# A change to a kernel

A Trainium2 kernel in raw Bass. Each change is traced through the code before it is run; then its result is given, and at the end why.

## The inputs

From the reference program:

~~~python
D_MODEL = 1024
BATCH = 1
SEQ = 2048
DEPTH = 1
CHUNK = 64
MIX_WIDTH = D_MODEL
ATTN_WIDTH = MIX_WIDTH // 2
SGU_WIDTH = MIX_WIDTH - ATTN_WIDTH
HEAD_DIM = 64
N_HEADS = ATTN_WIDTH // HEAD_DIM
KV_HEADS = 2
GQA_GROUP = N_HEADS // KV_HEADS
WINDOW = 128
WINDOW_CHUNKS = WINDOW // CHUNK
ROPE_THETA = 10000.0
SGU_BLOCK = 128
SGU_GROUPS = 4
SGU_GROUP_DIM = SGU_WIDTH // SGU_GROUPS
Q_DIM = N_HEADS * HEAD_DIM
KV_DIM = KV_HEADS * HEAD_DIM
IN_DIM = Q_DIM + 2 * KV_DIM + 2 * SGU_WIDTH
D_FF = int(math.ceil((8 * D_MODEL / 3) / 256) * 256)
NORM_EPS = 1e-6
NEG_INF = -1e30
kernel_name = "hymba_swa_sink_gmlp_sandwich_block"
_drawn_inputs = setup_inputs
def setup_inputs(seed: int = 0) -> dict:
    key = jax.random.key(seed)
    ks = jax.random.split(key, 18)
    f32 = jnp.float32
    def gain(k, n):
        return 1.0 + 0.05 * jax.random.normal(k, (DEPTH, n), f32)
    return {
        "x": jax.random.normal(ks[0], (BATCH, SEQ, D_MODEL), f32),
        "norm_mix_pre": gain(ks[1], D_MODEL),
        "norm_mix_post": gain(ks[2], D_MODEL),
        "w_in": jax.random.normal(ks[3], (DEPTH, D_MODEL, IN_DIM), f32) * D_MODEL ** -0.5,
        "attn_sinks": 0.5 * jax.random.normal(ks[4], (DEPTH, N_HEADS), f32),
        "sgu_ln_g": gain(ks[5], SGU_WIDTH),
        "sgu_ln_b": 0.02 * jax.random.normal(ks[6], (DEPTH, SGU_WIDTH), f32),
        "sgu_w": jax.random.normal(ks[7], (DEPTH, SGU_GROUPS, SGU_BLOCK, SGU_BLOCK), f32) * SGU_BLOCK ** -0.5,
        "sgu_b": 1.0 + 0.1 * jax.random.normal(ks[8], (DEPTH, SGU_GROUPS, SGU_BLOCK), f32),
        "norm_out_attn": gain(ks[9], ATTN_WIDTH),
        "norm_out_sgu": gain(ks[10], SGU_WIDTH),
        "w_out": jax.random.normal(ks[11], (DEPTH, MIX_WIDTH, D_MODEL), f32) * MIX_WIDTH ** -0.5,
        "norm_ffn_pre": gain(ks[12], D_MODEL),
        "norm_ffn_post": gain(ks[13], D_MODEL),
        "w_gate": jax.random.normal(ks[14], (DEPTH, D_MODEL, D_FF), f32) * D_MODEL ** -0.5,
        "w_up": jax.random.normal(ks[15], (DEPTH, D_MODEL, D_FF), f32) * D_MODEL ** -0.5,
        "w_down": jax.random.normal(ks[16], (DEPTH, D_FF, D_MODEL), f32) * D_FF ** -0.5,
    }
def setup_inputs(seed=0):
    import zlib
    import numpy as np
    out = dict(_drawn_inputs(seed))
    spreads = {}
    factors = {'attn_sinks': 8.0, 'sgu_ln_g': 3.015, 'sgu_ln_b': 7.019}
    for name, (base, spread) in spreads.items():
        noise = np.random.default_rng([zlib.crc32(name.encode()), seed]).standard_normal(out[name].shape)
        drawn = base * np.exp(spread * noise) if base else spread * noise
        out[name] = __import__('jax').numpy.asarray(drawn.astype(out[name].dtype))
    for name, factor in factors.items():
        out[name] = (out[name] * factor).astype(out[name].dtype)
    return out
~~~

## The kernel

This version passes the check below. Parts that the changes do not touch are left out, as marked.

~~~python
import numpy as np
import concourse.bass as bass
from concourse import mybir
F32 = mybir.dt.float32
F32R = mybir.dt.float32r
BF16 = mybir.dt.bfloat16
ALU = mybir.AluOpType
ACT = mybir.ActivationFunctionType
AX_X = mybir.AxisListType.X
P = 128
SEQ, D = 2048, 1024
KD = D // P
TILES = SEQ // P
HD, NH, KVH = 64, 8, 2
PAIRS = NH // KVH
AW = NH * HD
SW = 512
SG = SW // P
CH = 64
QKV = AW + 2 * KVH * HD
WIN = QKV + 2 * SW
DFF = 2816
BLK = 1024
NB = SEQ // BLK
BT = BLK // P
BP = BT // 2
GW = 256
NG = DFF // GW
GROUPS = NB * NG
HK = KD // 2
Q = HK * P
RAWS = 6
A11, A12, A22, L1, L2, L3, L4 = range(7)
B12, B22, B11, B21, R3, R1, R2, R4 = range(8)
UP_PRODUCTS = [(A11, B11), (L1, R1), (L2, R2), (L3, R3), (A12, B21), (L4, B22), (A22, R4)]
DOWN_PRODUCTS = [A11, L2, L3, A22, L1, L4, A12]
EPS = 1e-6
NEG = -1e30
def build_kernel(nc, x, x_t, w_in, w_out, w_gu, w_dn, gain_in, gain_out, post_mix, pre_ffn,
                 post_ffn, sinks, ln_g, ln_b, sgu_wt, sgu_bt, rope, out):
    mix_d = nc.dram_tensor("mix_d", (SEQ, D), F32).ap()
    x1_d = nc.dram_tensor("x1_d", (SEQ, D), F32).ap()
    h2_d = nc.dram_tensor("h2_d", (NB, P, BP, 7, Q), F32).ap()
    act_d = nc.dram_tensor("act_d", (NB, P, 7, BP, NG, P), F32).ap()
    KB = 1024
    START = 1152
    def at(name, kb, shape, dt=F32):
        return nc.alloc_sbuf_tensor_at(name, [P] + list(shape), dt, offset=START + int(kb * KB))
# ... lines 49 to 101 left out
    p1, p5, u2, u3 = (at(n, 188 + 2 * i, [512]) for i, n in enumerate(("p1", "p5", "u2", "u3")))
    v12, v21, v22 = (at(n, 196 + 2 * i, [512]) for i, n in enumerate(("v12", "v21", "v22")))
# ... lines 104 to 118 left out
    def small(name, *shape):
        t = at(name, place[0], shape)
        place[0] += (4 * int(np.prod(shape)) + 31) // 32 * 32 / KB
        return t
# ... lines 123 to 138 left out
    T0 = nc.alloc_psum_tensor("T0", [P, 512], F32)
    T1 = nc.alloc_psum_tensor("T1", [P, 512], F32)
    S = nc.alloc_psum_tensor("S", [P, 2, 512], F32)
    ZA = nc.alloc_psum_tensor("ZA", [P, 2, 512], F32)
    ZB = nc.alloc_psum_tensor("ZB", [P, 2, 512], F32)
    T = [T0, T1]
    M = [ZA, ZB]
    GU = [[T0[:, :], T1[:, :], ZA[:, 0, :], ZA[:, 1, :]], [ZB[:, 0, :], ZB[:, 1, :], S[:, 0, :], S[:, 1, :]]]
    DN = [T0[:, :], T1[:, :]]
    sem = nc.alloc_semaphore
    def pair(name):
        return [sem(f"{name}{i}") for i in range(2)]
# ... lines 151 to 172 left out
    y_done, x1_done, ssy_done, msy_ready = sem("y_done"), sem("x1_done"), sem("ssy_done"), sem("msy_ready")
# ... lines 174 to 178 left out
    tsum_done, t_hi_done, t_split = sem("tsum_done"), sem("t_hi_done"), sem("t_split")
    prod_done, pcopy_done = sem("prod_done"), sem("pcopy_done")
    u2_done, u3_done = sem("u2_done"), sem("u3_done")
    v22_done, v12_done, v21_done = sem("v22_done"), sem("v12_done"), sem("v21_done")
    th_done, sil_done, act_done, act_sums, act_out = sem("th_done"), sem("sil_done"), sem("act_done"), sem("act_sums"), sem("act_out")
# ... lines 184 to 192 left out
    def rows(t):
        return bass.ds(t * P, P)
    def flat(ap):
        return ap.rearrange("p a n -> p (a n)")
    def chunk(c):
        return slice(c * P, (c + 1) * P)
    def passed(e, name):
        e.sem_inc(name, 1)
    def final_tile(f):
        return 2 * f + 1 if f < TILES // 2 else 2 * f - TILES
    def add_x1(e, f):
        t = final_tile(f)
        e.wait_ge(x1r_in[f % 2], 16 * (f // 2 + 1))
        e.wait_ge(yf_done, f + 1)
        e.tensor_tensor(y[:, t, :], y[:, t, :], x1r[f % 2][:, :], ALU.add).then_inc(out_done, 1)
    def use_q(k):
        return 2 * k
    def use_p(k):
        return 2 * k + 1
    def over_tiles(e, body):
        body(0, 0, 0, 0, True)
        body(0, 1, 1, 0, True)
        with e.Fori(1, TILES // 2 - 1) as j:
            for par in range(2):
                body(j, par, 2, 0, True)
        body(TILES // 2 - 1, 0, 2, 0, False)
        body(TILES // 2 - 1, 1, 2, 1, False)
    def over_groups(e, body):
        for b in range(NB):
            body(b * NG, b, True, False)
            with e.Fori(1, NG - 1) as g:
                body(b * NG + g, b, False, False)
            body(b * NG + NG - 1, b, False, True)
    PIECES = [(c, wq_hi, wq_lo, slice(0, QKV)) for c in range(KD)] + \
             [(c, wg_hi, wg_lo, slice(QKV, WIN)) for c in range(KD)]
    def piece(i):
        c, hi, lo, w = PIECES[i]
        return c, w, wraw[i % RAWS][:, 0:w.stop - w.start], hi[:, c, :], lo[:, c, :]
    block = nc.Block()
    with block:
        @block.sync
        def _(e):
# ... lines 235 to 250 left out
            for m in (2, 3):
                e.wait_ge(ssx_done, m - 1)
                e.dma_start(xt[m % 2][:, :], x[m * P:(m + 1) * P, :]).then_inc(x_in[m % 2], 16)
            def tile(k, par, more, ahead=True):
                if more:
                    e.wait_ge(ssx_done, k + 3)
                    e.dma_start(xt[par][:, :], x[rows(k + 4), :]).then_inc(x_in[par], 16)
                if ahead:
                    e.wait_ge(zus_full, k + 1)
                    e.dma_start(hT_raw[par][:, :], x_t[bass.ds(k + 2, 1), :, :].rearrange("t p n -> (t p) n"))\
                        .then_inc(hT_in[par], 16)
                e.wait_ge(mix_done, 2 * k + 2)
                e.dma_start(mix_d[rows(k), :], mix[par][:, :]).then_inc(mix_out[par], 16)
            with e.Fori(0, TILES // 2 - 2) as j:
                for par in range(2):
                    tile(j * 2 + par, par, True)
            for k in range(TILES - 4, TILES - 2):
                tile(k, k % 2, False)
# ... lines 269 to 285 left out
            def load_mix(k, par):
                e.wait_ge(mixT_full, 2 * k - 2)
                e.dma_start(mixin[par][:, :], mix_d[rows(k), :]).then_inc(mix_in[par], 16)
            def h2_store(j):
                e.wait_ge(sums_done, 4 * j + 4)
                e.dma_start(h2_d[j // BP, :, j % BP, :, :], quarters[:, 1:8, :]).then_inc(h2_out, 16)
            def load_s(b, i):
                e.dma_start(s_raw[i][:, :, :], h2_d[b, :, :, UP_PRODUCTS[i][0], :]).then_inc(s_in[i], 16)
            def load_t(n):
                if n >= 2:
                    e.wait_ge(prod_done, 7 * n - 8)
                e.dma_start(t_raw[n % 2][:, 0:4, :], w_gu[n // 2 % NG, n % 2, :, :, :]).then_inc(t_in[n % 2], 16)
            def act_store(g):
                e.wait_ge(act_sums, 4 * g + 4)
                e.dma_start(act_d[g // NG, :, :, :, g % NG, :].rearrange("p s t n -> p (s t) n"),
                            ac[:, 1:8, :].rearrange("p s (t n) -> p (s t) n", n=P)).then_inc(act_out, 16)
            def tile2(k):
                j, par = k // 2, k % 2
                if k + 3 < TILES:
                    load_mix(k + 3, 1 - par)
                if k == TILES - 1:
                    e.wait_ge(mm2_full, TILES)
                    load_t(1)
                    load_s(0, 5)
                    load_s(0, 6)
                e.wait_ge(x1_done, k + 1)
                e.dma_start(x1_d[rows(k), :], xres[par][:, :]).then_inc(x1_out[par], 16)
                if k:
                    if k == TILES - 2:
                        e.wait_ge(wout_half, 1)
                        load_s(0, 3)
                        load_s(0, 4)
                    if par == 0:
                        h2_store(j - 1)
                    if k < TILES - 1:
                        e.wait_ge(h2n_done, k)
                        e.wait_ge(x1_out[1 - par], 16 * (j + par))
                        e.dma_start(xres[1 - par][:, :], x[rows(k + 1), :]).then_inc(xres_in[1 - par], 16)
# ... lines 324 to 353 left out
            def load_tb(i, kh, nh, c):
                e.dma_start(tb_raw[i % 2][:, half[c], :], w_dn[kh, nh, :, half[c], :]).then_inc(tb_in[i % 2 * 2 + c], 16)
            def load_sub(i, kh, nh, c):
                e.dma_start(tb_sub[i % 2][:, half[c], :], w_dn[kh, nh, :, half[c], :]).then_inc(tb_sub_in[c], 16)
            def load_sb(it):
                i, m = it // (TILES // 2), it % (TILES // 2)
                if it >= 2:
                    e.wait_ge(sb_split, it - 1)
                e.dma_start(sb_raw[it % 2][:, :, :], act_d[m // BP, :, DOWN_PRODUCTS[i], m % BP, :, :])\
                    .then_inc(sb_in[it % 2], 16)
            def load_x1(f):
                if f >= 2:
                    e.wait_ge(out_done, f - 1)
                e.dma_start(x1r[f % 2][:, :], x1_d[rows(final_tile(f)), :]).then_inc(x1r_in[f % 2], 16)
            def store_out(f):
                t = final_tile(f)
                e.wait_ge(out_done, f + 1)
                e.dma_start(out[rows(t), :], y[:, t, :]).then_inc(out_stored, 16)
# ... lines 372 to 425 left out
        def _(e):
# ... lines 427 to 435 left out
            def rstd_x(m, par):
                e.wait_ge(msx_ready, m + 1)
                e.tensor_tensor(rstdx[:, par:par + 1], msx[:, par:par + 1], mhalf[:, 0:1],
                                ALU.pow).then_inc(rstdx_ready, 1)
            def tile(j, par, before, last, ahead):
# ... lines 441 to 446 left out
                e.tensor_tensor(qrot[:, :].rearrange("p (i kv d) -> p kv i d", kv=KVH, d=HD),
                                ropeA[:, 0:AW].rearrange(qv, kv=KVH, d=HD),
                                ropeB[:, 0:AW].rearrange(qv, kv=KVH, d=HD), ALU.add).then_inc(rot_done, 1)
                e.tensor_tensor(krot[:, :], ropeA[:, AW:AW + P], ropeB[:, AW:AW + P],
                                ALU.add).then_inc(rot_done, 1)
                if not before:
                    e.wait_ge(consts, 16 * 7)
# ... lines 454 to 463 left out
                e.tensor_tensor(vn1[:, :], vhat[:, :], lng[:, :], ALU.mult).then_inc(vn1_done, 1)
                if before:
                    e.wait_ge(g_full, k)
                e.wait_ge(vn1_done, k + 1)
                e.tensor_tensor(vn[:, :], vn1[:, :], lnb[:, :], ALU.add).then_inc(vn_ready, 1)
                e.wait_ge(ms2_ready, k + 1)
                e.tensor_tensor(rs2[:, :], ms2[:, :], mhalf[:, 0:2], ALU.pow).then_inc(rs2_ready, 1)
            rstd_x(0, 0)
            rstd_x(1, 1)
            over_tiles(e, tile)
            def tile2(j, par, before, last, ahead):
                k = 2 * j + par
                e.wait_ge(msm_ready, k + 1)
                e.tensor_tensor(rstdm[:, par:par + 1], msm[:, par:par + 1], mhalf[:, 0:1],
                                ALU.pow).then_inc(rstdm_ready, 1)
                e.wait_ge(msy_ready, k + 1)
                e.tensor_tensor(rstdy[:, par:par + 1], msy[:, par:par + 1], mhalf[:, 0:1],
                                ALU.pow).then_inc(rstdy_ready, 1)
            def corner(n, g, u):
                e.wait_ge(pcopy_done, 2 * n + 2)
                e.wait_ge(u3_done, n + 1)
                if u:
                    e.wait_ge(sil_done, 4 * g + 1)
                elif not isinstance(g, int) or g:
                    e.wait_ge(act_done, 4 * g - 3)
                e.tensor_tensor(v22[:, :], u3[:, :], p5[:, :], ALU.add).then_inc(v22_done, 1)
            def group(g, b, first, last):
                for u in range(2):
                    corner(2 * g + u, g, u)
            tile2(0, 0, 0, 0, True)
            tile2(0, 1, 1, 0, True)
            with e.Fori(1, TILES // 2 - 2) as j:
                for par in range(2):
                    tile2(j, par, 2, 0, True)
            for par in range(2):
                tile2(TILES // 2 - 2, par, 2, 0, True)
            tile2(TILES // 2 - 1, 0, 2, 0, False)
            tile2(TILES // 2 - 1, 1, 2, 1, False)
            e.wait_ge(ssy_done, TILES)
            over_groups(e, group)
            for f in range(TILES):
                e.wait_ge(msf_ready, f + 1)
                if f >= 2:
                    e.wait_ge(yf_done, f - 1)
                e.tensor_tensor(rstdf[:, f % 2:f % 2 + 1], msf[:, f % 2:f % 2 + 1], mhalf[:, 0:1],
                                ALU.pow).then_inc(rstdf_ready, 1)
                if f < TILES - 1:
                    add_x1(e, f)
        @block.scalar
        def _(e):
            def stats_x(m, j, par):
                e.wait_ge(x_in[par], 16 * (j + 1))
                e.activation(squares1[:, :], xt[par][:, :], ACT.Square,
                             accum_out=ssx[:, par:par + 1]).then_inc(ssx_done, 1)
                e.wait_ge(ssx_done, m + 1)
                e.activation(msx[:, par:par + 1], ssx[:, par:par + 1], ACT.Copy, scale=1.0 / D,
                             bias=EPS).then_inc(msx_ready, 1)
            def h_hi(j, par):
                e.wait_ge(hT_in[par], 16 * j + 16)
                e.activation(hT_hi[par][:, :], hT_raw[par][:, :], ACT.Copy).then_inc(h_hi_done, 1)
# ... lines 524 to 566 left out
            def wout_hi_parts(first, end):
                if first == 0:
                    e.wait_ge(zqkv_full, TILES)
                else:
                    e.wait_ge(zus_full, TILES)
                e.wait_ge(consts, 16 * 7)
                for c in range(first, end):
                    e.wait_ge(wout_in[c], 16)
                    e.activation(wout_hi[:, c, :], wout_raw[c][:, :], ACT.Copy,
                                 scale=gcol_out[:, c:c + 1]).then_inc(wout_hi_done, 1)
            def mix_hi(k, par):
                for i in range(2):
                    e.wait_ge(mixT_full, 2 * k + i + 1)
                    e.activation(mixT_hi[par][:, i * 512:(i + 1) * 512], T[i][:, :], ACT.Copy).then_inc(mixT_hi_done, 1)
# ... lines 581 to 589 left out
            over_tiles(e, tile)
            def quarter_copies(k, j, odd, first=False):
                if not (odd or first):
                    e.wait_ge(h2_out, 16 * j)
                for i in range(2):
                    e.wait_ge(h2T_full, 2 * k + i + 1)
                    e.activation(quarters[:, (0, 3)[i] if odd else 1 + i, :], S[:, i, :], ACT.Copy)\
                        .then_inc(quarter_done, 1)
            def tile2(j, par, before, last, ahead, split=0):
                k = 2 * j + par
                if not last and before:
                    mix_hi(k + 1, 1 - par)
                if split == 4:
                    s_hi_part(0, 3)
                    s_hi_part(0, 4)
                if split == 1:
                    s_hi_part(0, 0)
                if split == 2:
                    s_hi_part(0, 1)
                    s_hi_part(0, 2)
                if split == 3:
                    t_hi_parts(0, 0)
                e.wait_ge(mm2_full, k + 1)
                e.activation(squares2[:, :], flat(M[par][:, :, :]), ACT.Square,
                             accum_out=ssm[:, par:par + 1]).then_inc(ssm_done, 1)
                e.wait_ge(ssm_done, k + 1)
                e.activation(msm[:, par:par + 1], ssm[:, par:par + 1], ACT.Copy, scale=1.0 / D,
                             bias=EPS).then_inc(msm_ready, 1)
                if before:
                    quarter_copies(k - 1, j, par == 0, before == 1)
                e.wait_ge(x1_done, k + 1)
                e.activation(squares2[:, :], xres[par][:, :], ACT.Square,
                             accum_out=ssy[:, par:par + 1]).then_inc(ssy_done, 1)
                e.wait_ge(ssy_done, k + 1)
                e.activation(msy[:, par:par + 1], ssy[:, par:par + 1], ACT.Copy, scale=1.0 / D,
                             bias=EPS).then_inc(msy_ready, 1)
            def s_hi_part(b, i):
                e.wait_ge(s_in[i], 16 * b + 16)
                e.activation(s_hi[i][:, :, :], s_raw[i][:, :, :], ACT.Copy).then_inc(s_hi_done, 1)
            def t_hi_parts(n, u):
                e.wait_ge(t_in[u], 8 * (n - u) + 16)
                if not isinstance(n, int) or n >= 2:
                    e.wait_ge(prod_done, 7 * n - 8)
                e.activation(t_hi[u][:, 0:3, :], t_raw[u][:, 1:4, :], ACT.Copy).then_inc(t_hi_done, 1)
                e.wait_ge(tsum_done, 4 * n + 2)
                e.activation(t_hi[u][:, 3:5, :], t_raw[u][:, 4:6, :], ACT.Copy).then_inc(t_hi_done, 1)
                e.wait_ge(tsum_done, 4 * n + 4)
                e.activation(t_hi[u][:, 5:7, :], t_raw[u][:, 6:8, :], ACT.Copy).then_inc(t_hi_done, 1)
            tile2(0, 0, 0, 0, True)
            tile2(0, 1, 1, 0, True)
            with e.Fori(1, TILES // 2 - 2) as j:
                for par in range(2):
                    tile2(j, par, 2, 0, True)
            for k in range(TILES - 4, TILES - 1):
                tile2(k // 2, k % 2, 2, 0, True, k - TILES + 5)
            tile2(TILES // 2 - 1, 1, 2, 1, False, 4)
            def copies(n, u):
                e.wait_ge(prod_done, 7 * n + 1)
                if not isinstance(n, int) or n:
                    e.wait_ge(u2_done, n)
                e.activation(p1[:, :], GU[u][0], ACT.Copy).then_inc(pcopy_done, 1)
                e.wait_ge(prod_done, 7 * n + 2)
                if not isinstance(n, int) or n:
                    e.wait_ge(v22_done, n)
                e.activation(p5[:, :], GU[u][1], ACT.Copy).then_inc(pcopy_done, 1)
            def tanh(i, src):
                e.activation(th[i][:, :], src, ACT.Tanh, scale=0.5).then_inc(th_done, 1)
            def group(g, b, first, last):
                n = 2 * g
                if first and b == 0:
                    e.wait_ge(h2n_done, TILES)
                if first and b:
                    for i in range(4, 7):
                        s_hi_part(b, i)
                copies(n, 0)
                if first and b == 0:
                    s_hi_part(0, 5)
                    s_hi_part(0, 6)
                    quarter_copies(TILES - 1, 0, True)
                    for p in range(2):
                        e.wait_ge(x1_out[p], 8 * TILES)
                t_hi_parts(n + 1, 1)
                e.wait_ge(v22_done, n + 1)
                if not (first and b == 0):
                    e.wait_ge(sil_done, 4 * g - 1)
                tanh(0, v22[:, :])
                e.wait_ge(prod_done, 7 * n + 5)
                if not (first and b == 0):
                    e.wait_ge(sil_done, 4 * g)
                tanh(1, GU[0][0])
                e.wait_ge(v12_done, n + 1)
                e.wait_ge(sil_done, 4 * g + 1)
                tanh(0, v12[:, :])
                e.wait_ge(v21_done, n + 1)
                e.wait_ge(sil_done, 4 * g + 2)
                tanh(1, v21[:, :])
                copies(n + 1, 1)
                if not (last and b + 1 == NB):
                    t_hi_parts(n + 2, 0)
                if last and b + 1 < NB:
                    for i in range(4):
                        s_hi_part(b + 1, i)
            over_groups(e, group)
            half = [slice(0, 6), slice(6, NG)]
            def tb_hi_part(i, c):
                e.activation(tb_hi[i % 2][:, half[c], :], tb_raw[i % 2][:, half[c], :], ACT.Copy).then_inc(tb_hi_done, 1)
            def sb_hi_part(it):
                e.wait_ge(sb_in[it % 2], 16 * (it // 2) + 16)
                if it >= 2:
                    e.wait_ge(dn_done, it - 1)
                e.activation(sb_hi[it % 2][:, :, :], sb_raw[it % 2][:, :, :], ACT.Copy).then_inc(sb_hi_done, 1)
            def squares(f):
                t, c = final_tile(f), slice(f % 2, f % 2 + 1)
                e.wait_ge(y_added, 33 + f if f < TILES // 2 else 41 + f)
                if f >= 2:
                    e.wait_ge(rstdf_ready, f - 1)
                e.activation(squares3[:, :], y[:, t, :], ACT.Square, accum_out=ssf[:, c]).then_inc(ssf_done, 1)
                e.wait_ge(ssf_done, f + 1)
                e.activation(msf[:, c], ssf[:, c], ACT.Copy, scale=1.0 / D, bias=EPS).then_inc(msf_ready, 1)
            def squares_half(c):
                e.wait_ge(y_added, 7 * TILES // 2 - 8 * c)
                e.activation(squares3[:, c * 512:(c + 1) * 512], y[:, TILES - 2, c * 512:(c + 1) * 512], ACT.Square,
                             accum_out=ssl[:, c:c + 1]).then_inc(ssl_done, 1)
# ... lines 713 to 719 left out
            for it in range(7 * TILES // 2):
# ... lines 721 to 725 left out
                if m in (5, 6 if i else 7) and i < 6:
                    c = m // 6
                    if i == 0:
                        e.wait_ge(tb_sum, 3 + 3 * c)
                    elif i < 4:
                        e.wait_ge(tb_sum, (8, 12, 14)[i - 1] - 1 + c)
                    else:
# ... lines 733 to 745 left out
        def _(e):
            def h_lo(m, par):
                e.wait_ge(h_hi_done, m + 1)
                e.tensor_tensor(hT_lo[par][:, :], hT_raw[par][:, :], hT_hi[par][:, :].bitcast(F32),
                                ALU.subtract).then_inc(h_split, 1)
            def rope_products(m, par):
                e.wait_ge(zqkv_full, m + 1)
                if not isinstance(m, int) or m:
                    e.wait_ge(rot_done, 2 * m)
                e.wait_ge(rstdx_ready, m + 1)
# ... lines 756 to 767 left out
            def tile(j, par, before, last, ahead):
# ... lines 769 to 782 left out
                if not before:
                    e.wait_ge(consts, 16 * 7)
                    e.tensor_scalar(first_q, first_q, pbias[0:CH, 0:1], None, ALU.add).then_inc(masked, 1)
                    e.wait_ge(masked, 1)
                e.tensor_reduce(mraw[:, :], S[:, :, :].rearrange("p a (h n) -> p (a h) n", n=P), AX_X,
# ... lines 788 to 799 left out
                e.wait_ge(mv_done, k + 1)
                e.tensor_scalar(varm[:, :], mv[:, 1:2], EPS, None, ALU.add).then_inc(var_ready, 1)
                if last:
                    wout_lo_parts(2, 3)
# ... lines 804 to 808 left out
                e.wait_ge(exp_done, 9 * k + 9)
                e.tensor_tensor(dtot[:, :], den[:, :], esink[:, :], ALU.add).then_inc(dtot_done, 1)
                e.wait_ge(dtot_done, k + 1)
                e.reciprocal(rden[:, :], dtot[:, :]).then_inc(rden_done, 1)
# ... lines 813 to 822 left out
                for g in range(SG):
                    ins = e.scalar_tensor_tensor(out=sB[:, chunk(g)], in0=S[:, 1, chunk(g)], scalar=sgub[:, g:g + 1],
                                                 in1=gel[:, chunk(g)], op0=ALU.add, op1=ALU.mult)
                ins.then_inc(sB_done, 1)
                e.wait_ge(pv_done, k + 1)
# ... lines 828 to 836 left out
            def wout_lo_parts(first, end):
                for c in range(first, end):
                    e.wait_ge(wout_hi_done, c + 1)
                    e.scalar_tensor_tensor(out=wout_lo[:, c, :], in0=wout_raw[c][:, :], scalar=gcol_out[:, c:c + 1],
                                           in1=wout_hi[:, c, :].bitcast(F32), op0=ALU.mult,
                                           op1=ALU.subtract).then_inc(wout_split, 1)
            def mix_lo(k, par):
                for i in range(2):
                    e.wait_ge(mixT_hi_done, 2 * k + i + 1)
                    half = slice(i * 512, (i + 1) * 512)
                    e.tensor_tensor(mixT_lo[par][:, half], T[i][:, :], mixT_hi[par][:, half].bitcast(F32),
                                    ALU.subtract).then_inc(mixT_split, 1)
# ... lines 849 to 862 left out
            def pair_sums(j):
                e.wait_ge(quarter_done, 4 * j + 4)
                q = quarters
                if not isinstance(j, int) or j:
                    e.wait_ge(h2_out, 16 * j)
                e.tensor_tensor(q[:, 4, :], q[:, 0, :], q[:, 3, :], ALU.add).then_inc(sums_done, 1)
                e.tensor_tensor(q[:, 6, :], q[:, 1, :], q[:, 0, :], ALU.subtract).then_inc(sums_done, 1)
                e.wait_ge(sums_done, 4 * j + 1)
                e.tensor_tensor(q[:, 5, :], q[:, 4, :], q[:, 1, :], ALU.subtract).then_inc(sums_done, 1)
                e.wait_ge(sums_done, 4 * j + 3)
                e.tensor_tensor(q[:, 7, :], q[:, 2, :], q[:, 5, :], ALU.subtract).then_inc(sums_done, 1)
            def tile2(j, par, before, last, ahead, split=0):
                k = 2 * j + par
                if not last and before:
                    mix_lo(k + 1, 1 - par)
                if split == 4:
                    s_lo_part(0, 3)
                    s_lo_part(0, 4)
                if split == 1:
                    s_lo_part(0, 0)
                if split == 2:
                    s_lo_part(0, 1)
                    s_lo_part(0, 2)
                if split == 3:
                    t_sums(0, 0)
                    t_lo_parts(0, 0)
                e.wait_ge(rstdm_ready, k + 1)
                e.scalar_tensor_tensor(out=ytmp[:, :], in0=flat(M[par][:, :, :]), scalar=rstdm[:, par:par + 1],
                                       in1=postm[:, :], op0=ALU.mult, op1=ALU.mult).then_inc(y_done, 1)
                e.wait_ge(xres_in[par], 16 * (j + 1))
                e.wait_ge(y_done, k + 1)
                e.tensor_tensor(xres[par][:, :], ytmp[:, :], xres[par][:, :], ALU.add).then_inc(x1_done, 1)
                if before:
                    if par == 0:
                        pair_sums(j - 1)
                    e.wait_ge(h2T_full, 2 * k)
                e.wait_ge(rstdy_ready, k + 1)
                e.scalar_tensor_tensor(out=h2n[:, :], in0=xres[par][:, :], scalar=rstdy[:, par:par + 1],
                                       in1=pref[:, :], op0=ALU.mult, op1=ALU.mult).then_inc(h2n_done, 1)
            def s_lo_part(b, i):
                e.wait_ge(s_hi_done, 7 * b + i + 1)
                e.tensor_tensor(s_lo[i][:, :, :], s_raw[i][:, :, :], s_hi[i][:, :, :].bitcast(F32),
                                ALU.subtract).then_inc(s_split, 1)
            def t_sums(n, u):
                t = t_raw[u]
                e.wait_ge(t_in[u], 8 * (n - u) + 16)
                e.tensor_tensor(t[:, R3, :], t[:, B22, :], t[:, B12, :], ALU.subtract).then_inc(tsum_done, 1)
                e.tensor_tensor(t[:, R1, :], t[:, B12, :], t[:, B11, :], ALU.subtract).then_inc(tsum_done, 1)
                e.wait_ge(tsum_done, 4 * n + 2)
                e.tensor_tensor(t[:, R2, :], t[:, B22, :], t[:, R1, :], ALU.subtract).then_inc(tsum_done, 1)
                if not isinstance(n, int) or n >= 2:
                    e.wait_ge(prod_done, 7 * n - 7)
                e.wait_ge(tsum_done, 4 * n + 3)
                e.tensor_tensor(t[:, R4, :], t[:, B21, :], t[:, R2, :], ALU.subtract).then_inc(tsum_done, 1)
            def t_lo_parts(n, u):
                e.wait_ge(tsum_done, 4 * n + 4)
                for c, (first, end) in enumerate(((1, 4), (4, 6), (6, 8))):
                    e.wait_ge(t_hi_done, 3 * n + c + 1)
                    e.tensor_tensor(t_lo[u][:, first:end, :], t_raw[u][:, first:end, :],
                                    t_hi[u][:, first - 1:end - 1, :].bitcast(F32), ALU.subtract).then_inc(t_split, 1)
            tile2(0, 0, 0, 0, True)
            tile2(0, 1, 1, 0, True)
            with e.Fori(1, TILES // 2 - 2) as j:
                for par in range(2):
                    tile2(j, par, 2, 0, True)
            for k in range(TILES - 4, TILES - 1):
                tile2(k // 2, k % 2, 2, 0, True, k - TILES + 5)
            tile2(TILES // 2 - 1, 1, 2, 1, False, 4)
            def chain(n, u):
                e.wait_ge(prod_done, 7 * n + 3)
                e.wait_ge(pcopy_done, 2 * n + 1)
                e.tensor_tensor(u2[:, :], GU[u][2], p1[:, :], ALU.add).then_inc(u2_done, 1)
                e.wait_ge(prod_done, 7 * n + 4)
                e.wait_ge(u2_done, n + 1)
                if not isinstance(n, int) or n:
                    e.wait_ge(v22_done, n)
                e.tensor_tensor(u3[:, :], GU[u][3], u2[:, :], ALU.add).then_inc(u3_done, 1)
            def upper(n, u):
                e.wait_ge(prod_done, 7 * n + 6)
                e.tensor_tensor(v12[:, :], GU[u][1], u2[:, :], ALU.add).then_inc(v12_done, 1)
            def lower(n, u):
                e.wait_ge(prod_done, 7 * n + 7)
                e.tensor_tensor(v21[:, :], GU[u][3], u2[:, :], ALU.add).then_inc(v21_done, 1)
            def silu(count, slot, i, src):
                e.wait_ge(th_done, count)
                e.scalar_tensor_tensor(out=sil[:, slot, :], in0=th[i][:, :], scalar=1.0, in1=src,
                                       op0=ALU.add, op1=ALU.mult).then_inc(sil_done, 1)
            def gated(slot, src):
                e.scalar_tensor_tensor(out=ac[:, slot, :], in0=sil[:, slot, :], scalar=0.5, in1=src,
                                       op0=ALU.mult, op1=ALU.mult).then_inc(act_done, 1)
            def gated_start(g):
                e.wait_ge(sil_done, 4 * g + 4)
                e.wait_ge(v22_done, 2 * g + 2)
                gated(3, v22[:, :])
                e.wait_ge(prod_done, 14 * g + 12)
                gated(1, GU[1][0])
            def upper_end(g):
                upper(2 * g + 1, 1)
                e.wait_ge(v12_done, 2 * g + 2)
                gated(2, v12[:, :])
            def gated_end(g):
                e.wait_ge(v21_done, 2 * g + 2)
                gated(0, v21[:, :])
                e.wait_ge(act_done, 4 * g + 4)
                e.tensor_tensor(ac[:, 4, :], ac[:, 0, :], ac[:, 3, :], ALU.add).then_inc(act_sums, 1)
                e.tensor_tensor(ac[:, 6, :], ac[:, 1, :], ac[:, 0, :], ALU.subtract).then_inc(act_sums, 1)
                e.wait_ge(act_sums, 4 * g + 1)
                e.tensor_tensor(ac[:, 5, :], ac[:, 4, :], ac[:, 1, :], ALU.subtract).then_inc(act_sums, 1)
                e.wait_ge(act_sums, 4 * g + 3)
                e.tensor_tensor(ac[:, 7, :], ac[:, 2, :], ac[:, 5, :], ALU.subtract).then_inc(act_sums, 1)
            def group(g, b, first, last):
                n = 2 * g
                begin, switch, final = first and b == 0, last and b + 1 < NB, last and b + 1 == NB
                if first and not begin:
                    s_lo_part(b, 5)
                    s_lo_part(b, 6)
                    e.wait_ge(v21_done, n)
                elif not begin:
                    lower(n - 1, 1)
                    gated_end(g - 1)
                if not first:
                    t_sums(n + 1, 1)
                chain(n, 0)
                if begin:
                    s_lo_part(0, 5)
                    s_lo_part(0, 6)
                if first:
                    t_sums(n + 1, 1)
                t_lo_parts(n + 1, 1)
                if begin:
                    pair_sums(TILES // 2 - 1)
                if first and not begin:
                    gated_end(g - 1)
                if begin:
                    e.wait_ge(h2T_full, 2 * TILES)
                    e.wait_ge(x1_done, TILES)
                else:
                    e.wait_ge(act_done, 4 * g)
                silu(4 * g + 1, 3, 0, v22[:, :])
                silu(4 * g + 2, 1, 1, GU[0][0])
                upper(n, 0)
                silu(4 * g + 3, 2, 0, v12[:, :])
                lower(n, 0)
                silu(4 * g + 4, 0, 1, v21[:, :])
                if not final:
                    t_sums(n + 2, 0)
                chain(n + 1, 1)
                if not final:
                    t_lo_parts(n + 2, 0)
                else:
                    tb_lo_part(0, 0)
                    tb_lo_part(0, 1)
                    sb_lo_part(0)
                if switch:
                    s_lo_part(b + 1, 0)
                    s_lo_part(b + 1, 1)
                if begin:
                    e.wait_ge(h2_out, 8 * TILES)
                else:
                    e.wait_ge(act_out, 16 * g)
                gated_start(g)
                if switch:
                    s_lo_part(b + 1, 2)
                    s_lo_part(b + 1, 3)
                upper_end(g)
# ... lines 1028 to 1034 left out
            def tb_lo_part(i, c):
                e.wait_ge(tb_hi_done, 2 * i + c + 1)
                e.tensor_tensor(tb_lo[i % 2][:, half[c], :], tb_raw[i % 2][:, half[c], :],
                                tb_hi[i % 2][:, half[c], :].bitcast(F32), ALU.subtract).then_inc(tb_split, 1)
            def sb_lo_part(it):
                e.wait_ge(sb_hi_done, it + 1)
                e.tensor_tensor(sb_lo[it % 2][:, :, :], sb_raw[it % 2][:, :, :], sb_hi[it % 2][:, :, :].bitcast(F32),
                                ALU.subtract).then_inc(sb_split, 1)
            over_groups(e, group)
            def tb_sums(i, c, op):
                e.tensor_tensor(tb_raw[i % 2][:, half[c], :], tb_raw[i % 2][:, half[c], :],
                                tb_sub[i % 2][:, half[c], :], op).then_inc(tb_sum, 1)
            def add_back(c, n):
                e.wait_ge(tb_in[2 + c], 16)
                if n:
                    e.wait_ge(tb_sum, 3 * c + n)
                e.tensor_tensor(tb_raw[1][:, half[c], :], tb_raw[1][:, half[c], :],
                                (tb_hi, tb_lo)[n][0][:, half[c], :].bitcast(F32), ALU.add).then_inc(tb_sum, 1)
            def tb_work(i, m):
                if i == 0 and m in (2, 3):
# ... lines 1055 to 1069 left out
                if i == 2 and m in (0, 1):
                    e.wait_ge(dn_done, TILES)
                    e.tensor_tensor(tb_raw[1][:, half[m], :], tb_hi[1][:, half[m], :].bitcast(F32),
                                    tb_lo[1][:, half[m], :].bitcast(F32), ALU.add).then_inc(tb_sum, 1)
                if i == 2 and m in (3, 4):
                    e.wait_ge(tb_sub_in[m - 3], 48)
# ... lines 1076 to 1080 left out
            def drain(it):
# ... lines 1082 to 1090 left out
                if i == 1:
                    ins = e.tensor_tensor(even[:, high], dn, even[:, low], ALU.add)
                if i == 2:
                    ins = e.tensor_tensor(odd[:, high], dn, even[:, high], ALU.add)
                if i == 3:
                    ins = e.tensor_tensor(odd[:, low], dn, odd[:, high], ALU.add)
                if i == 4:
                    e.tensor_tensor(odd[:, high], dn, odd[:, high], ALU.add)
                if i in (4, 5):
                    ins = e.tensor_tensor(even[:, high], dn, even[:, high], ALU.add)
                if i == 6:
                    ins = e.tensor_tensor(even[:, low], dn, even[:, low], ALU.add)
                ins.then_inc(y_added, 1)
            def weigh(half):
                e.wait_ge(yf_done, TILES - 1)
                e.tensor_tensor(postf[:, half], y[:, TILES - 2, half], postf[:, half], ALU.mult).then_inc(tail_done, 1)
            def scale_out(f):
                t = final_tile(f)
                e.wait_ge(rstdf_ready, f + 1)
                e.scalar_tensor_tensor(out=y[:, t, :], in0=y[:, t, :], scalar=rstdf[:, f % 2:f % 2 + 1],
                                       in1=postf[:, :], op0=ALU.mult, op1=ALU.mult).then_inc(yf_done, 1)
# ... lines 1112 to 1131 left out
            e.scalar_tensor_tensor(out=msf[:, 1:2], in0=ssl[:, 0:1], scalar=1.0 / D, in1=msl[:, :],
                                   op0=ALU.mult, op1=ALU.add).then_inc(msf_ready, 1)
            e.wait_ge(x1r_in[1], 8 * TILES)
            e.wait_ge(rstdf_ready, TILES)
            for c, half in enumerate((slice(512, D), slice(0, 512))):
                e.wait_ge(tail_done, c + 1)
                e.scalar_tensor_tensor(out=y[:, TILES - 2, half], in0=postf[:, half], scalar=rstdf[:, 1:2],
                                       in1=x1r[1][:, half], op0=ALU.mult, op1=ALU.add).then_inc(out_done, 1)
        @block.tensor
        def _(e):
            def three(out_ap, lhi, llo, rhi, rlo, start, stop):
                e.matmul(out_ap, lhi, rhi, start=start, stop=False)
                e.matmul(out_ap, lhi, rlo, start=False, stop=False)
                return e.matmul(out_ap, llo, rhi, start=False, stop=stop)
            def z_columns(out_ap, par, hi, lo, w):
                for c in range(KD):
                    ins = three(out_ap, hT_hi[par][:, chunk(c)], hT_lo[par][:, chunk(c)], hi[:, c, w],
                                lo[:, c, w], c == 0, c == KD - 1)
                return ins
            def z_first(parts, pieces):
                for c in range(KD):
                    e.wait_ge(win_split, pieces + c + 1)
                    for out_ap, hi, lo, w in parts:
                        ins = three(out_ap, hT_hi[0][:, chunk(c)], hT_lo[0][:, chunk(c)], hi[:, c, w],
                                    lo[:, c, w], c == 0, c == KD - 1)
                return ins
            def z_qkv(m, par):
                e.wait_ge(h_split, m + 1)
                e.wait_ge(rope_mul, 3 * m)
                e.wait_ge(v_done, 3 * m)
                z_columns(ZA[:, 0, :], par, wq_hi, wq_lo, slice(0, AW))
                z_columns(ZA[:, 1, 0:2 * P], par, wq_hi, wq_lo, slice(AW, QKV)).then_inc(zqkv_full, 1)
            def mix_transposes(k, j, par):
                e.wait_ge(mix_in[par], 16 * (j + 1))
                if not isinstance(k, int) or k:
                    e.wait_ge(mixT_split, 2 * k)
                for i in range(2):
                    for c in range(4):
                        ins = e.transpose(T[i][:, chunk(c)], mixin[par][:, chunk(4 * i + c)], ident[:, :])
                    ins.then_inc(mixT_full, 1)
            def first_products(first, end):
                for c in range(first, end):
                    e.wait_ge(wout_split, c + 1)
                    for a in range(2):
                        w = slice(a * 512, (a + 1) * 512)
                        ins = three(M[0][:, a, :], mixT_hi[0][:, chunk(c)], mixT_lo[0][:, chunk(c)],
                                    wout_hi[:, c, w], wout_lo[:, c, w], c == 0, c == KD - 1)
                return ins
            def tile(j, par, before, last, ahead):
# ... lines 1181 to 1207 left out
                for i in range(PAIRS):
                    for half, keys in enumerate((kA[par], kB)):
                        for kv in range(KVH):
                            r = slice(kv * HD, (kv + 1) * HD)
                            ins = e.matmul(S[half * CH:(half + 1) * CH, kv, chunk(i)],
                                           qT[r, i * P + half * CH:i * P + (half + 1) * CH], keys[r, :],
                                           start=True, stop=True)
                ins.then_inc(s_full, 1)
                if not last:
# ... lines 1217 to 1229 left out
                for g in range(SG):
                    ins = e.matmul(S[:, 1, chunk(g)], sgu_w[:, g, :], vn[:, chunk(g)], start=True, stop=True)
                ins.then_inc(g_full, 1)
                e.wait_ge(t_drained[0], use_p(k) + 1)
                e.wait_ge(t_drained[1], use_p(k) + 1)
                e.wait_ge(v_done, 3 * k + 3)
                for h in range(NH):
                    kv = h // PAIRS
                    for half, vals in enumerate((vA[par], vB)):
                        ins = e.matmul(S[half * CH:(half + 1) * CH, 0, h * HD:(h + 1) * HD],
                                       probsT[:, h * P + half * CH:h * P + (half + 1) * CH],
                                       vals[:, kv * HD:(kv + 1) * HD], start=True, stop=True)
                ins.then_inc(pv_done, 1)
            e.wait_ge(pool_consts, 5)
# ... lines 1244 to 1247 left out
            def h2_transposes(k, first=False):
                e.wait_ge(h2n_done, k + 1)
                if not first:
                    e.wait_ge(quarter_done, 2 * k)
                for i in range(2):
                    for c in range(4):
                        ins = e.transpose(S[:, i, chunk(c)], h2n[:, chunk(4 * i + c)], ident[:, :])
                    ins.then_inc(h2T_full, 1)
            def tile2(j, par, before, last, ahead):
                k = 2 * j + par
                if not last:
                    mix_transposes(k + 1, j + par, 1 - par)
                e.wait_ge(mixT_split, 2 * k + 2)
                if before == 2:
                    e.wait_ge(y_done, k - 1)
                if before == 0:
                    ins = first_products(KD // 2, KD)
                elif last:
                    for c in range(KD):
                        for a in range(2):
                            w = slice(a * 512, (a + 1) * 512)
                            ins = three(M[par][:, a, :], mixT_hi[par][:, chunk(c)], mixT_lo[par][:, chunk(c)],
                                        wout_hi[:, c, w], wout_lo[:, c, w], c == 0, c == KD - 1)
                        if c == KD // 2 - 1:
                            ins.then_inc(wout_half, 1)
                else:
                    for a in range(2):
                        for c in range(KD):
                            w = slice(a * 512, (a + 1) * 512)
                            ins = three(M[par][:, a, :], mixT_hi[par][:, chunk(c)], mixT_lo[par][:, chunk(c)],
                                        wout_hi[:, c, w], wout_lo[:, c, w], c == 0, c == KD - 1)
                ins.then_inc(mm2_full, 1)
                if before:
                    if before == 1:
                        e.wait_ge(aO_done, TILES)
                    h2_transposes(k - 1, before == 1)
            over_tiles(e, tile2)
            def up_half(n, g, u, first, begin):
                for i, (s, t) in enumerate(UP_PRODUCTS):
                    if not begin and i == 0:
                        e.wait_ge((sil_done, act_done)[u], 4 * g - 2)
                    if not begin and i in (1, 3):
                        e.wait_ge((v12_done, v21_done)[i // 2], n - 1)
                    if i < 3:
                        e.wait_ge(t_split, 3 * n + i + 1)
                    if first and u == 0:
                        e.wait_ge(s_split, 7 * (0 if begin else 1) + i + 1)
                    if begin and i == 0 and u:
                        e.wait_ge(y_done, TILES)
                    if begin and i == 2:
                        if u:
                            e.wait_ge(quarter_done, 2 * TILES)
                        else:
                            e.wait_ge(y_done, TILES - 1)
                    if i in (4, 5):
                        e.wait_ge(pcopy_done, 2 * n + i - 3)
                    if i == 6:
                        e.wait_ge(u3_done, n + 1)
                    bank = GU[u][i if i < 4 else (0, 1, 3)[i - 4]]
                    for k in range(HK):
                        w = slice(k * P, (k + 1) * P)
                        hi, lo = t_hi[u][:, t - 1, w], t_lo[u][:, t, w]
                        e.matmul(bank, hi, s_hi[i][:, :, w], start=i < 4 and k == 0, stop=False, skip_group_check=True)
                        e.matmul(bank, hi, s_lo[i][:, :, w], start=False, stop=False, skip_group_check=True)
                        ins = e.matmul(bank, lo, s_hi[i][:, :, w], start=False, stop=k == HK - 1, skip_group_check=True)
                    ins.then_inc(prod_done, 1)
                    if begin and u == 0 and i == 3:
                        h2_transposes(TILES - 1)
            def group(g, b, first, last):
                begin = first and b == 0
                up_half(2 * g, g, 0, first, begin)
                up_half(2 * g + 1, g, 1, first, begin)
            for b in range(NB):
                group(b * NG, b, True, False)
                with e.Fori(1, NG) as g:
                    group(b * NG + g, b, False, False)
            def down(it, par, first):
                e.wait_ge(sb_split, it + 1)
                if not first:
                    e.wait_ge(y_added, it - 1)
                for k in range(NG):
                    ins = three(DN[par], sb_hi[par][:, k, :], sb_lo[par][:, k, :], tb_hi_of[:, k, :],
                                tb_lo_of[:, k, :], k == 0, k == NG - 1)
                ins.then_inc(dn_done, 1)
            e.wait_ge(sil_done, 4 * GROUPS)
            for i in range(7):
                tb_hi_of, tb_lo_of = tb_hi[i % 2], tb_lo[i % 2]
                e.wait_ge(tb_split, 2 * i + 2)
                if i == 0:
                    down(0, 0, True)
                    down(1, 1, True)
                with e.Fori(1 if i == 0 else 0, TILES // 4) as j:
                    for par in range(2):
                        down(TILES // 2 * i + 2 * j + par, par, False)
def rope_table():
    inv = np.float32(1) / (10000.0 ** (np.arange(0, HD, 2) / HD)).astype(np.float32)
    ang = (np.arange(SEQ, dtype=np.float32)[:, None] * inv[None, :]).astype(np.float32).astype(np.float64)
    t = np.concatenate([np.cos(ang), -np.sin(ang), np.sin(ang)], axis=1).astype(np.float32)
    return np.ascontiguousarray(t.reshape(TILES, P, 96).transpose(1, 0, 2))
def kernel(x, norm_mix_pre, norm_mix_post, w_in, attn_sinks, sgu_ln_g, sgu_ln_b, sgu_w, sgu_b,
# ... lines 1348 to 1350 left out
    def cols(*v):
        return np.concatenate([np.asarray(a)[0] for a in v]).reshape(KD, P).T
    def quads(w):
        w = np.asarray(w)[0].reshape(2, HK, P, NG, 2, P).transpose(3, 2, 0, 4, 1, 5)
        return np.stack([w[:, :, a, b] for a, b in ((0, 1), (1, 1), (0, 0), (1, 0))], axis=2)
    def bcast(v):
        return np.broadcast_to(np.asarray(v)[0], (P, np.asarray(v).shape[1]))
# ... lines 1358 to 1370 left out
    args = {n: nc.dram_tensor(n, a.shape, mybir.dt.from_np(a.dtype), kind="ExternalInput").ap()
            for n, a in arrays.items()}
    out = nc.dram_tensor("out", (SEQ, D), F32, kind="ExternalOutput").ap()
# ... lines 1374 to 1377 left out
~~~

## The check

Each version is built for the chip and then run in the instruction-level simulator with its race detector on. The run must end, and the outputs must be finite and agree with the reference within bounds. A version can fail by a data race, a semaphore race, a deadlock, NaN or inf, wrong values, a read of memory that it has not written, or a refusal by the build. The simulator fills memory that was never written with NaN and refuses most reads of bytes that still belong to an earlier tile.

## Change 1, to the kernel above

~~~diff
--- before.py
+++ after.py
@@ -479,17 +479,6 @@
                 e.wait_ge(msy_ready, k + 1)
                 e.tensor_tensor(rstdy[:, par:par + 1], msy[:, par:par + 1], mhalf[:, 0:1],
                                 ALU.pow).then_inc(rstdy_ready, 1)
-            def corner(n, g, u):
-                e.wait_ge(pcopy_done, 2 * n + 2)
-                e.wait_ge(u3_done, n + 1)
-                if u:
-                    e.wait_ge(sil_done, 4 * g + 1)
-                elif not isinstance(g, int) or g:
-                    e.wait_ge(act_done, 4 * g - 3)
-                e.tensor_tensor(v22[:, :], u3[:, :], p5[:, :], ALU.add).then_inc(v22_done, 1)
-            def group(g, b, first, last):
-                for u in range(2):
-                    corner(2 * g + u, g, u)
             tile2(0, 0, 0, 0, True)
             tile2(0, 1, 1, 0, True)
             with e.Fori(1, TILES // 2 - 2) as j:
@@ -500,7 +489,6 @@
             tile2(TILES // 2 - 1, 0, 2, 0, False)
             tile2(TILES // 2 - 1, 1, 2, 1, False)
             e.wait_ge(ssy_done, TILES)
-            over_groups(e, group)
             for f in range(TILES):
                 e.wait_ge(msf_ready, f + 1)
                 if f >= 2:
@@ -665,10 +653,11 @@
                 if first and b == 0:
                     s_hi_part(0, 5)
                     s_hi_part(0, 6)
-                    quarter_copies(TILES - 1, 0, True)
                     for p in range(2):
                         e.wait_ge(x1_out[p], 8 * TILES)
                 t_hi_parts(n + 1, 1)
+                if first and b == 0:
+                    quarter_copies(TILES - 1, 0, True)
                 e.wait_ge(v22_done, n + 1)
                 if not (first and b == 0):
                     e.wait_ge(sil_done, 4 * g - 1)
@@ -928,7 +917,7 @@
             for k in range(TILES - 4, TILES - 1):
                 tile2(k // 2, k % 2, 2, 0, True, k - TILES + 5)
             tile2(TILES // 2 - 1, 1, 2, 1, False, 4)
-            def chain(n, u):
+            def chain(n, u, g):
                 e.wait_ge(prod_done, 7 * n + 3)
                 e.wait_ge(pcopy_done, 2 * n + 1)
                 e.tensor_tensor(u2[:, :], GU[u][2], p1[:, :], ALU.add).then_inc(u2_done, 1)
@@ -937,6 +926,13 @@
                 if not isinstance(n, int) or n:
                     e.wait_ge(v22_done, n)
                 e.tensor_tensor(u3[:, :], GU[u][3], u2[:, :], ALU.add).then_inc(u3_done, 1)
+                e.wait_ge(pcopy_done, 2 * n + 2)
+                e.wait_ge(u3_done, n + 1)
+                if u:
+                    e.wait_ge(sil_done, 4 * g + 1)
+                elif not isinstance(g, int) or g:
+                    e.wait_ge(act_done, 4 * g - 3)
+                e.tensor_tensor(v22[:, :], u3[:, :], p5[:, :], ALU.add).then_inc(v22_done, 1)
             def upper(n, u):
                 e.wait_ge(prod_done, 7 * n + 6)
                 e.tensor_tensor(v12[:, :], GU[u][1], u2[:, :], ALU.add).then_inc(v12_done, 1)
@@ -982,7 +978,7 @@
                     gated_end(g - 1)
                 if not first:
                     t_sums(n + 1, 1)
-                chain(n, 0)
+                chain(n, 0, g)
                 if begin:
                     s_lo_part(0, 5)
                     s_lo_part(0, 6)
@@ -1006,7 +1002,7 @@
                 silu(4 * g + 4, 0, 1, v21[:, :])
                 if not final:
                     t_sums(n + 2, 0)
-                chain(n + 1, 1)
+                chain(n + 1, 1, g)
                 if not final:
                     t_lo_parts(n + 2, 0)
                 else:
@@ -1311,7 +1307,7 @@
                         e.matmul(bank, hi, s_lo[i][:, :, w], start=False, stop=False, skip_group_check=True)
                         ins = e.matmul(bank, lo, s_hi[i][:, :, w], start=False, stop=k == HK - 1, skip_group_check=True)
                     ins.then_inc(prod_done, 1)
-                    if begin and u == 0 and i == 3:
+                    if begin and u == 0 and i == 5:
                         h2_transposes(TILES - 1)
             def group(g, b, first, last):
                 begin = first and b == 0
~~~

### Trace

1. The diff in order.
   - gpsimd: `corner` and `group` go, with their waits on `pcopy_done`, `u3_done`, `sil_done` and `act_done`, and the write of `v22`. `over_groups(e, group)` goes too.
   - scalar, first group: `quarter_copies(TILES - 1, 0, True)` moves from before the `x1_out` waits to after `t_hi_parts(n + 1, 1)`. It touches S, `quarters` slots 0 and 3, and `quarter_done`.
   - vector: `chain` takes `g` and gains the four waits and the add `u3 + p5 -> v22`, incrementing `v22_done`. Both callers pass `g`.
   - tensor: `h2_transposes(TILES - 1)` moves from after product 3 to after product 5 of the first half.

2. Operands of the moved add. `v22`, `u3` and `p5` are fp32 SBUF tensors of [128, 512], all starting at partition 0. A VectorE `tensor_tensor` may read two SBUF inputs in the same start quadrant. `v22_done` still rises once per n, so its numbering is unchanged.

3. Are the inputs complete? At n=0, `u3_done` >= 1 follows the vector's own u3 add. The Trainium skill says a same-engine read-after-write on VectorE still needs the semaphore, and `e.wait_ge(u3_done, n + 1)` is that wait. `pcopy_done` >= 2 needs the scalar copy of p5, which waits `prod_done` >= 2. At n=10 the values are 22 and 11; at the last n=43 they are 88 and 44. Each names the right producer.

4. Can v22 be overwritten early? At u=1, g=0, the old readers are `tanh(0, v22)` and silu 1. `sil_done` >= 1 follows `th_done` >= 1, so both have finished. At u=0, g=1, the reader is `gated(3, v22)`, the first of four `act_done` increments of group 0; the wait is 4*1-3 = 1. At g=11 it is 41, where group 10's gated(3) makes exactly 41. At g=21 it is 81. The symbolic g inside `Fori` takes the `elif` branch as well. At g=0 there is no old v22 value.

5. What did v22's bytes hold before group 0? gpsimd had waited `ssy_done` >= 16 ahead of its first corner. On vector, the last `tile2` waits `rstdy_ready` >= 16, which gpsimd gives after `msy_ready` >= 16, which scalar gives after `ssy_done` >= 16. Scalar's `h2n_done` >= 16 also precedes pcopy. Vector thus inherits every order gpsimd had, and gpsimd's own last work precedes `rstdy_ready` 16.

6. Other buffers in the chain. u3 for n+1 is written after `wait_ge(v22_done, n)` in its own indexing, so the new reader has finished. p5 is rewritten by scalar after the same count. u2 for n+1 is guarded by waits on vector ahead of it: the silus of v12 and v21 wait `th_done`, which scalar gives after `v12_done` and `v21_done` n+1, so `upper` and `lower` for n are complete before the chain for n+1; the lower for n-1 is complete before chain n through the `v21_done` wait in `gated_end` (for a group that starts block 1, `v21_done` >= n is waited).
   v22's later readers: silu waits `th_done`, after scalar's `v22_done` wait; `gated_start` waits `v22_done` >= 2g+2. Both see a finished write.

7. Does the added wait block vector against itself? At u=0, g=11, `gated_end(10)` comes after the chain. Before it, group 10 has run `gated_start` (act_done 42) and `upper_end` (43). The wait is 41, so it is met. At u=1, silu 4g+1 has been issued before chain(n+1). pcopy 2n+4 needs scalar past tanh 4, which needs `v21_done` n+1 and `sil_done` 4g+2, both issued earlier on vector.

8. Start of group 0, tensor against scalar against vector. Tensor products 0 to 3 need t_split 1 to 3 and s_split 1 to 4, from the earlier tiles. Product 4 needs `pcopy_done` 1 and s_split 5, made in the last tile2. Product 5 needs `pcopy_done` 2 and s_split 6. That s_lo part follows chain(0,0), which needs prod_done 4 and pcopy 2; scalar then gives `s_hi_part(0, 5)` before the moved copy. So product 5 can run before any of the transposes.

9. Does the moved copy close a cycle? Scalar: copies, s_hi 5 and 6, x1_out waits, t_hi_parts(1,1) needing tsum_done 6 and 8, then h2T_full 31 and 32. Vector: chain, s_lo 5 and 6, t_sums(1,1), t_lo_parts(1,1), pair_sums(7). `t_sums` waits only t_in, since n=1 skips the prod wait. Neither needs the transposes until quarter_copies. Tensor after product 5 waits h2n_done 16 and quarter_done 30, both past. Then pair_sums gets quarter_done 32, and the `h2_out` count follows from the sync store, whose last call is not printed. Product 6 waits s_split 7 and u3_done 1, independent of the copy.

10. PSUM banks. The transposes write S, which are GU[1][2] and GU[1][3]. Half 0 uses T0, T1 and ZA, so its open sums in T0 and T1 lose no written bits. In half 1, product 2 waits quarter_done 32 before writing S[:,0], and product 3 follows it in tensor order. Scalar reads S only after h2T_full 31 and 32. No two engines share a bank there.

11. An indirect order is lost: formerly `t_hi[1]` and, through t_hi_done, `t_lo[1]` were written after h2T_full 32. Could either overlay `h2n`, which tensor now reads later? The lines that place these buffers are left out. Printed evidence: vector waits `h2T_full` 32 immediately before the first `silu`, which points to `sil` over h2n. `sil` is live together with t_hi and t_lo in every group, so those cannot share its bytes. xres under t_hi is covered by the x1_out waits, still ahead of t_hi_parts(1,1). The th writes stay behind quarter_copies. This stays open only as to layout.

12. `quarters` slots 0 and 3: scalar's k=14 copy had waited h2_out 112, so earlier stores are complete, and pair_sums(7) waits for the new values. The `ac` writes still wait h2_out 128, which implies the h2 store was made.

13. gpsimd now reaches the final loop early. It stops at `msf_ready` >= 1 before touching rstdf, then needs x1r_in and yf_done in `add_x1`. Those are produced only with the down products well under way, so nothing runs early. drain, tb_work, tile and kernel are partly left out and unchanged.

14. Weighing: no count is unmet and no reader loses its guard in the printed lines. The riskiest new access is t_hi[1]/t_lo[1] written while h2n is still to be transposed; the `h2T_full` wait placed at `silu` argues the overlay lies elsewhere. For v22 itself, `sil_done` 4g+1 and `act_done` 4g-3 close the overwrite. The forecast is a pass.

Verdict before the run: it passes the check (chance of passing: 90 in 100).

### Result

The version passed the check. It also gave the right result on a Trainium2 chip.

## Why change 1 passed

A near version failed with a data race:

~~~text
RaceCondition: Single-core race (core 0)
WRITE(t_hi1_142) without proper synchronization with prior op READ(xres1_109) that updates x1_out1 to 128, but this WRITE only waited on x1_out1 >= 112. The prior op is SDMA packets on HWDGE queue of SP (qSPDynamicHW) engines 0,1,2,3,4,5,6,7,8,9,10,11,12,13,14,15 (#146 on engine 0).
Prior Instruction I-491 :  SP DMACopy wait:S[x1_done]>=16 out=[dt.float32@x1_d_set+1966080:[[1024, 128], [1, 1024]]] in=[dt.float32@xres1_109_set:[[1024, 128], [1, 1024]]] queue=qSPDynamicHW mode=Copy oob_is_err=True cce_op=AluOpType.bypass single_packet=False ant_dge_precooked=True  update:S[x1_out1]+=16
[cut]
~~~

From that version to this one:

~~~diff
--- before.py
+++ after.py
@@ -654,9 +654,9 @@
                     s_hi_part(0, 5)
                     s_hi_part(0, 6)
+                    for p in range(2):
+                        e.wait_ge(x1_out[p], 8 * TILES)
                 t_hi_parts(n + 1, 1)
                 if first and b == 0:
                     quarter_copies(TILES - 1, 0, True)
-                    for p in range(2):
-                        e.wait_ge(x1_out[p], 8 * TILES)
                 e.wait_ge(v22_done, n + 1)
                 if not (first and b == 0):
~~~

The easiest place to break is scalar's start of group 0, where the change moves `quarter_copies(TILES - 1, 0, True)` behind `t_hi_parts(n + 1, 1)`. What must stay in front of that call is `e.wait_ge(x1_out[p], 8 * TILES)`, which waits for 128 on both semaphores.

In the near version those waits stood after `t_hi_parts`. Its message names the pair: WRITE of `t_hi1_142` against the store's READ of `xres1_109`, with the write covered only to `x1_out1 >= 112`. The 112 likely comes from sync's `e.wait_ge(x1_out[1 - par], 16 * (j + par))` at k = 14, inherited through the last load of `xres`. The store of tile 15 raises the count to 128. The two buffers therefore share bytes, though their placement is not printed.

The deciding rule comes from the message and the code: a compute instruction that takes over bytes that a DMA is reading may be issued only once its engine knows that DMA complete, here by the wait for its full completion count. The Trainium skill says likewise that only the full count shows a DMA complete.

The moved add keeps its guards: `pcopy_done` 2n+2 and `u3_done` n+1 for its inputs, `sil_done` 4g+1 or `act_done` 4g-3 for the old `v22`. The late transposes close no cycle, because the work in front of the moved copy needs none of them.

The trace in hindsight. The forecast was right. Step 11 decided it: "xres under t_hi is covered by the x1_out waits", which the near run confirms. Step 9 is false in "`t_sums` waits only t_in": `t_sums(1, 1)` also waits `tsum_done` 6 and 7, both raised by its own earlier adds. Step 10 is false in "its open sums in T0 and T1": after product 5 both are finished, and the open sum is in `ZA[:, 1, :]`, awaiting product 6; that bank is also apart from S. Step 11's doubt whether `t_hi[1]` or `t_lo[1]` overlays `h2n` rested on left-out placement lines; the clean race detector run shows no such race. Its guess that `sil` overlays `h2n` remains unproved.

To carry over. When a block is moved past a write into reused SBUF bytes, check that the full-count wait for the DMA still reading the old tile remains in front of that write, as `x1_out` at 128 does before `t_hi_parts` here.
